# A change to a kernel

A Trainium2 kernel in Tile. Each change is traced through the code before it is run; then its result is given, and at the end why.

## The inputs

From the reference program:

~~~python
D_MODEL = 1024
BATCH = 1
SEQ = 512
DEPTH = 1
HEAD_DIM = 64
N_Q_HEADS = 8
N_KV_HEADS = 2
Q_PER_KV = N_Q_HEADS // N_KV_HEADS
ATTN_WIDTH = N_Q_HEADS * HEAD_DIM
KV_WIDTH = N_KV_HEADS * HEAD_DIM
WINDOW = 128
ATTN_BLOCK = WINDOW
ROPE_THETA = 10000.0
CONV_WIDTH = D_MODEL - ATTN_WIDTH
CONV_K = 3
IN_PROJ_WIDTH = ATTN_WIDTH + 2 * KV_WIDTH + 3 * CONV_WIDTH
SPLITS = (ATTN_WIDTH, ATTN_WIDTH + KV_WIDTH, ATTN_WIDTH + 2 * KV_WIDTH,
          ATTN_WIDTH + 2 * KV_WIDTH + CONV_WIDTH, ATTN_WIDTH + 2 * KV_WIDTH + 2 * CONV_WIDTH)
PEER_HEADS = 8
PEER_KEYS = 128
PEER_EXPERTS = PEER_KEYS * PEER_KEYS
PEER_TOPK = 16
PEER_QDIM = 256
PEER_HALF = PEER_QDIM // 2
PEER_CHUNK = 128
N_MOD = 6
EPS = 1e-6
NEG = -1e30
kernel_name = "hymba_swa_sink_shortconv_peer_adaln"
_drawn_inputs = setup_inputs
def setup_inputs(seed: int = 0) -> dict:
    key = jax.random.key(seed)
    ks = jax.random.split(key, 20)
    f32 = jnp.float32
    D = D_MODEL
    def nrm(k, shape, scale):
        return jax.random.normal(k, shape, f32) * scale
    return {
        "x": nrm(ks[0], (BATCH, SEQ, D), 1.0),
        "c": nrm(ks[1], (BATCH, D), 1.0),
        "positions": jnp.broadcast_to(jnp.arange(SEQ, dtype=jnp.int32)[None, :], (BATCH, SEQ)),
        "ada_w": nrm(ks[2], (DEPTH, D, N_MOD * D), 0.5 * D ** -0.5),
        "ada_b": nrm(ks[3], (DEPTH, N_MOD * D), 0.02),
        "norm1_g": 1.0 + nrm(ks[4], (DEPTH, D), 0.02),
        "w_in": nrm(ks[5], (DEPTH, D, IN_PROJ_WIDTH), D ** -0.5),
        "q_norm_g": 1.0 + nrm(ks[6], (DEPTH, HEAD_DIM), 0.02),
        "k_norm_g": 1.0 + nrm(ks[7], (DEPTH, HEAD_DIM), 0.02),
        "sinks": nrm(ks[8], (DEPTH, N_Q_HEADS), 0.5),
        "conv_w": nrm(ks[9], (DEPTH, CONV_K, CONV_WIDTH), CONV_K ** -0.5),
        "attn_out_g": 1.0 + nrm(ks[10], (DEPTH, ATTN_WIDTH), 0.02),
        "conv_out_g": 1.0 + nrm(ks[11], (DEPTH, CONV_WIDTH), 0.02),
        "w_out": nrm(ks[12], (DEPTH, D, D), D ** -0.5),
        "norm2_g": 1.0 + nrm(ks[13], (DEPTH, D), 0.02),
        "peer_wq": nrm(ks[14], (DEPTH, D, PEER_HEADS * PEER_QDIM), D ** -0.5),
        "peer_subkeys": nrm(ks[15], (DEPTH, PEER_HEADS, 2, PEER_KEYS, PEER_HALF), PEER_HALF ** -0.5),
        "peer_u": nrm(ks[16], (DEPTH, PEER_EXPERTS, D), D ** -0.5),
        "peer_v": nrm(ks[17], (DEPTH, PEER_EXPERTS, D), (PEER_HEADS * PEER_TOPK) ** -0.5),
    }
def setup_inputs(seed=0):
    import zlib
    import numpy as np
    out = dict(_drawn_inputs(seed))
    spreads = {}
    factors = {'norm1_g': 7.287,
     'q_norm_g': 8.0,
     'k_norm_g': 8.0,
     'sinks': 64.0,
     'attn_out_g': 8.0,
     'conv_out_g': 8.0,
     'norm2_g': 8.0,
     'peer_wq': 4.088,
     'peer_subkeys': 4.095,
     'peer_u': 4.596,
     'peer_v': 4.069}
    for name, (base, spread) in spreads.items():
        noise = np.random.default_rng([zlib.crc32(name.encode()), seed]).standard_normal(out[name].shape)
        drawn = base * np.exp(spread * noise) if base else spread * noise
        out[name] = __import__('jax').numpy.asarray(drawn.astype(out[name].dtype))
    for name, factor in factors.items():
        out[name] = (out[name] * factor).astype(out[name].dtype)
    return out
~~~

## The kernel

This version passes the check below. Parts that the changes do not touch are left out, as marked.

~~~python
import numpy as np
from contextlib import ExitStack
import concourse.bass as bass
import concourse.tile as tile
from concourse import mybir
F32 = mybir.dt.float32
F32R = mybir.dt.float32r
F16 = mybir.dt.float16
BF16 = mybir.dt.bfloat16
I32 = mybir.dt.int32
U32 = mybir.dt.uint32
AF = mybir.ActivationFunctionType
OP = mybir.AluOpType
X = mybir.AxisListType.X
PSUM = bass.MemoryType.PSUM
P = 128
T = 512
NCH = 4
D = 1024
DC = 8
ND = 3
TD = ND * P
HT = 32
TU = TD - HT
GT = T - TD
NEG = -1e30
EPS = 1e-6
NJ = 128
JG = 8
TB = 32
NB = TD // TB
GS = 32768.0
RING = 3
LOOK = 3
SPILL = 68
EARLY = 2
STB = 2
LD = 5
AHEAD = 7
LAST = 8
NR = 3
WHEN = (-1, 0, 2, 3)
PACE = (1.6, 4.4)
PLAN = ("q0 q1 k P2 M r0 V R P3 r1 q2 C00 r2 q3 T C01 M r3 M C02 A0 C10 M C11 A1 M C12 B0 C20 M M M A2 C21 B1 A3 "
        "C30 M C22 C31 C32 S B2 N B3 M M M")
SM = {}
_o = 0
for _n, _w in (("c", 8), ("ada_b", 48), ("n1g", 8), ("n2g", 8), ("qg", 1), ("kg", 1), ("ag", 4), ("cg", 4),
               ("cw", 12), ("sink", 8)):
    SM[_n] = (_o, _o + _w)
    _o += _w
NSM = _o
CS = {}
_o = 0
for _n, _w in (("ident", 128), ("iota", 128), ("invf", 1), ("blk", 128), ("perm", 128), ("mask", 256)):
    CS[_n] = (_o, _o + _w)
    _o += _w
NCS = _o
KEEP = 257
def constants():
    c = np.zeros((P, NCS), np.float32)
    r = np.arange(P)
    def put(name, a):
        c[:, CS[name][0]:CS[name][1]] = a
    put("ident", np.eye(P))
    put("blk", (r[:, None] // 64 == r[None, :] // 64))
    m = r[None, :]
    k = r[:, None]
    put("perm", np.where((m % 64 < 32) & (k == m + 32), -1.0, 0.0) + np.where((m % 64 >= 32) & (k == m - 32), 1.0, 0.0))
    kk = np.arange(256)[None, :]
    dist = r[:, None] + P - kk
    put("mask", np.where((dist >= 0) & (dist < P), 0.0, NEG))
    put("iota", np.broadcast_to(r[None, :], (P, P)))
    invf = (10000.0 ** -(np.arange(0, 64, 2) / 64.0)).astype(np.float32)
    put("invf", invf[r % 32][:, None])
    return c
def body(tc, p):
    nc = tc.nc
    es = ExitStack()
    def pool(name, bufs=1, **kw):
        st = ExitStack()
        return st.enter_context(tc.tile_pool(name=name, bufs=bufs, **kw)), st
    cp, cp_s = pool("cp")
    dp, dp_s = pool("dp", space=bass.MemoryType.DRAM)
    psm, psm_s = pool("psm", bufs=6, space=PSUM)
    psa, psa_s = pool("psa", bufs=2, space=PSUM)
    ld, ld_s = pool("ld")
    hl, hl_s = pool("hl")
    rt, rt_s = pool("rt", side="right")
    R2 = dict(tag="s2", bufs=3)
    tp, tp_s = pool("tp", side="right")
    T2 = dict(tag="t2", bufs=9)
    xp, xp_s = pool("xp", side="right")
    def bank(name):
        return psm.tile([P, 512], F32, tag="m", name=name)
    sm = cp.tile([P, NSM], F32, name="sm")
    nc.sync.dma_start(sm, p["small"])
    cst = cp.tile([P, KEEP], F32, name="cst")
    nc.sync.dma_start(cst, p["cst"][:, 0:KEEP])
    xT = xp.tile([P, DC, T], F32, name="xT")
    for k in range(0, DC, 2):
        nc.sync.dma_start(xT[:, k:k + 2, :], p["xT"][:, k:k + 2, :])
    def S(n, i=None, w=1):
        a, b = SM[n]
        return sm[:, a:b] if i is None else sm[:, a + i:a + i + w]
    def C(n):
        a, b = CS[n]
        return cst[:, a:b]
    ident = C("ident")
    ones = cp.tile([P, P], F32, name="ones")
    nc.vector.memset(ones, 1.0)
    eps = cp.tile([P, 1], F32, name="eps")
    nc.vector.memset(eps, EPS)
    eps64 = cp.tile([P, 1], F32, name="eps64")
    nc.vector.memset(eps64, 64 * EPS)
    iota1 = cp.tile([P, 32, 4], F16, name="iota1")
    nc.vector.tensor_copy(iota1.rearrange("p a b -> p (a b)"), C("iota"))
    iotaH = cp.tile([P, 8, 4], F16, name="iotaH")
    nc.vector.tensor_copy(iotaH, C("iota")[:, 0:P:16, None].to_broadcast([P, 8, 4]))
    iotaA = cp.tile([P, 16, 16], F16, name="iotaA")
    nc.vector.tensor_copy(iotaA, C("iota")[:, 0:16, None].to_broadcast([P, 16, 16]))
    mod = cp.tile([P, 48], F32, name="mod")
    s1 = cp.tile([P, 8], F32, name="s1")
    s2 = cp.tile([P, 8], F32, name="s2")
    csig = cp.tile([P, 8], F32, name="csig")
    ccol = cp.tile([P, 8], F32, name="ccol")
    nc.scalar.activation(csig, S("c"), AF.Exp, scale=-1.0)
    nc.vector.tensor_scalar_add(csig, csig, 1.0)
    nc.vector.reciprocal(csig, csig)
    nc.vector.tensor_mul(ccol, csig, S("c"))
    def rows_of(dst, cols):
        dg = ld.tile([P, 8, P], F32, tag="ld", bufs=LD, name="dg")
        nc.vector.tensor_mul(dg, ident[:, None, :].to_broadcast([P, 8, P]), cols[:, :, None].to_broadcast([P, 8, P]))
        for k in range(2):
            ps = psa.tile([P, 512], F32, tag="a", name="ro")
            nc.tensor.matmul(ps, ones, dg[:, 4 * k:4 * k + 4, :], start=True, stop=True)
            nc.scalar.activation(dst[:, k * 512:(k + 1) * 512], ps, AF.Copy)
    a1, a1_s = pool("a1")
    cact = a1.tile([P, D], F32, name="cact")
    rows_of(cact, ccol)
    cs2 = a1.tile([P, NCS - KEEP], F32, name="cs2")
    blk, perm, mask = (cs2[:, CS[n][0] - KEEP:CS[n][1] - KEEP] for n in ("blk", "perm", "mask"))
    mark = [None]
    def after(ins, mark):
        if mark is not None:
            tc.add_manual_dep(ins.ins, mark.ins.name, mybir.DependencyInfo(
                mybir.DependencyClass.Sync, mybir.DependencyReason.DATA), reason="pace")
    def split(h, l, f, by=nc.vector, when=None):
        nc.scalar.activation(h, f, AF.Copy)
        after(by.tensor_sub(l, f, h.bitcast(F32)), when)
    def load(src):
        raw = ld.tile([P, D], F32, tag="ld", bufs=LD, name="raw")
        nc.sync.dma_start(raw, src)
        return raw
    def parts(src, by=nc.vector, when=None):
        raw = load(src)
        h = hl.tile([P, D], F32R, tag="h", bufs=4, name="hi")
        l = hl.tile([P, D], F32R, tag="l", bufs=4, name="lo")
        split(h, l, raw, by, when)
        return h, l
    def weights_of(src, by=nc.vector, when=None):
        h, l = parts(src.rearrange("p a b -> p (a b)"), by, when)
        return (lambda k: h[:, k * P:(k + 1) * P]), (lambda k: l[:, k * P:(k + 1) * P])
    def mm3(ps, w, rh, rl, ks=range(DC), k0=0, k1=DC - 1):
        wh, wl = w
        for k in ks:
            nc.tensor.matmul(ps, wh(k), rh(k), start=(k == k0), stop=False)
            nc.tensor.matmul(ps, wh(k), rl(k), start=False, stop=False)
            mark[0] = nc.tensor.matmul(ps, wl(k), rh(k), start=False, stop=(k == k1))
    def ada(cols, mark=None):
        for b in cols:
            if mark is None:
                raw = load(p["ada"][b])
            else:
                raw = a1.tile([P, D], F32, tag="ada", bufs=2, name="ada")
                after(nc.sync.dma_start(raw, p["ada"][b]), mark)
            junk = rt.tile([P, D], BF16, name="junk", **R2)
            nc.vector.scalar_tensor_tensor(junk, raw, 1.0, cact, op0=OP.mult, op1=OP.mult,
                                           accum_out=mod[:, b:b + 1])
    def tmp(name):
        return tp.tile([P, T], F32, name=name, **T2)
    def squared(b, so_far=None):
        q = tmp("sq")
        nc.scalar.activation(q, b, AF.Square)
        if so_far is not None:
            nc.vector.tensor_add(q, q, so_far)
        return q
    def modulated(h, l, x, r, s, b):
        f = tmp("f")
        nc.vector.scalar_tensor_tensor(f, x, s, r, op0=OP.mult, op1=OP.mult)
        nc.scalar.activation(h, f, AF.Identity, bias=b)
        nc.vector.scalar_tensor_tensor(l, f, b, h.bitcast(F32), op0=OP.add, op1=OP.subtract)
        return f
    def square(ps, b, i, n, w=None):
        q = tmp("sq")
        nc.scalar.activation(q, b, AF.Square)
        nc.tensor.matmul(ps, ones if w is None else w, q, start=(i == 0), stop=(i == n - 1))
    def grouped(ps, q, first, last):
        for c in range(NCH):
            end = nc.tensor.matmul(ps[32 * c:32 * c + 32, 0:P], ones[:, 0:32], q[:, c * P:(c + 1) * P], start=first,
                                   stop=last)
        return end
    def grouped_root(ps, n):
        r = cp.tile([P, P], F32, tag="r", name="r", bufs=1)
        nc.scalar.activation(r, ps[:, 0:P], AF.Sqrt, scale=1.0 / n, bias=eps)
        nc.vector.reciprocal(r, r)
        return r
    spread_end = [None]
    def spread(r):
        ps = psa.tile([P, 512], F32, tag="a", name="rr")
        for c in range(NCH):
            spread_end[0] = nc.tensor.matmul(ps[:, c * P:(c + 1) * P], ident[:, 32 * c:32 * c + 1].to_broadcast([P, P]),
                                             r, start=True, stop=True)
        return ps
    def rstd(ps, n):
        r = tmp("rstd")
        nc.scalar.activation(r, ps, AF.Sqrt, scale=1.0 / n, bias=eps)
        nc.vector.reciprocal(r, r)
        return r
    modv = mod.rearrange("p (a k) -> p a k", a=6)
    adabv = S("ada_b").rearrange("p (a k) -> p a k", a=6)
    ps = bank("ss1")
    sq = None
    for k in range(DC):
        sq = squared(xT[:, k, :], sq)
    nc.tensor.matmul(ps, ones, sq, start=True, stop=True)
    r1 = rstd(ps, D)
    hH = a1.tile([P, DC, T], F32R, tag="hH", name="hH")
    hL = a1.tile([P, DC, T], F32R, tag="hL", name="hL")
    hh, hlo = (lambda k: hH[:, k, :]), (lambda k: hL[:, k, :])
    FIRST = (4, 5, 0, 1)
    pj, wj = {}, {}
    psr = [None]
    def ada_rows(r):
        if r % 2 == 0:
            psr[0] = psa.tile([P, 2, 2, P], F32, tag="a", name="psr")
        ps = psr[0][:, r % 2]
        for n in range(2):
            w = load(p["adaR"][r, n].rearrange("p a b -> p (a b)"))
            for i in range(4):
                kb = 4 * n + i
                nc.tensor.matmul(ps, ccol[:, kb:kb + 1].to_broadcast([P, P]), w[:, i * 256:(i + 1) * 256],
                                 start=(kb == 0), stop=(kb == DC - 1))
        return ps
    ORDER = (*range(DC - NR, DC), *range(DC - NR))
    def some_weights(m):
        for b, w in zip(FIRST, WHEN):
            if w == m:
                wj[b] = weights_of(p["w_in"][b])
    some_weights(-1)
    for m, k in enumerate(ORDER):
        if k < DC - NR:
            ada((k, 8 + k))
        else:
            ps = ada_rows(m)
            for q in range(2):
                pick = rt.tile([P, P], F32, tag="pick", name="pick", bufs=1)
                nc.vector.scalar_tensor_tensor(pick, ps[:, q, :], 1.0, ident, op0=OP.mult, op1=OP.mult,
                                               accum_out=modv[:, q, k:k + 1])
        nc.vector.tensor_add(modv[:, 0:2, k], modv[:, 0:2, k], adabv[:, 0:2, k])
        nc.vector.scalar_tensor_tensor(s1[:, k:k + 1], mod[:, 8 + k:9 + k], 1.0, S("n1g", k), op0=OP.add, op1=OP.mult)
        f = tmp("f")
        nc.vector.tensor_mul(f, xT[:, k, :], r1)
        nc.scalar.activation(f, f, AF.Identity, scale=s1[:, k:k + 1], bias=mod[:, k:k + 1])
        split(hH[:, k, :], hL[:, k, :], f)
        some_weights(m)
        if m == 4:
            nc.sync.dma_start(cs2, p["cst"][:, KEEP:])
    for b in FIRST:
        pj[b] = bank("pj")
    for k in ORDER:
        for b in FIRST:
            mm3(pj[b], wj[b], hh, hlo, [k], ORDER[0], ORDER[-1])
    pos = tmp("pos").bitcast(I32)
    nc.sync.dma_start(pos, p["pos"].partition_broadcast(P))
    cosT = a1.tile([P, T], F32, name="cosT")
    sinT = a1.tile([P, T], F32, name="sinT")
    ang = tmp("f")
    nc.vector.tensor_scalar_mul(ang, pos, C("invf"))
    nr = tmp("f2")
    MAGIC = 12582912.0
    nc.vector.tensor_scalar(nr, ang, float(1.0 / (2 * np.pi)), MAGIC, op0=OP.mult, op1=OP.add)
    nc.vector.tensor_scalar_sub(nr, nr, MAGIC)
    c1 = 6.28125
    c2 = float(np.float32(np.float16(2 * np.pi - c1)))
    c3 = float(np.float32(2 * np.pi - c1 - c2))
    for cc in (c1, c2, c3):
        nc.vector.scalar_tensor_tensor(ang, nr, -cc, ang, op0=OP.mult, op1=OP.add)
    nc.vector.tensor_scalar(ang, ang, 3.1415925, -3.1415925, op0=OP.min, op1=OP.max)
    nc.scalar.activation(sinT, ang, AF.Sin)
    nc.vector.scalar_tensor_tensor(nr, ang, -1.0, ang, op0=OP.mult, op1=OP.max)
    nc.vector.tensor_scalar(nr, nr, -1.0, float(np.pi / 2), op0=OP.mult, op1=OP.add)
    nc.scalar.activation(cosT, nr, AF.Sin)
    qT = a1.tile([P, 4, T], F32, name="qT")
    kT = a1.tile([P, T], F32, name="kT")
    vN = a1.tile([P, NCH, P], F32, name="vN")
    convT = a1.tile([P, 4, T], F32, name="convT")
    attnT = a1.tile([P, 4, T], F32, name="attnT")
    def proj(b):
        w = weights_of(p["w_in"][b])
        ps = bank("pj")
        mm3(ps, w, hh, hlo)
        return ps
    def qk0(ps):
        ss = bank("ss")
        square(ss, ps, 0, 1, blk)
        return ss
    ssq = psa.tile([P, NCH, 8], F32, tag="a", name="ssq")
    rq = a1.tile([P, NCH, 8], F32, name="rq")
    def q0(ps, b):
        qn = tmp("qn")
        nc.scalar.activation(qn, ps, AF.Identity, scale=S("qg"))
        q = tmp("sq")
        nc.scalar.activation(q, ps, AF.Square)
        for c in range(NCH):
            nc.tensor.matmul(ssq[:, c, b:b + 5:4], q[:, c * P:(c + 1) * P], blk[:, 0:65:64], start=True, stop=True)
        return qn
    def qk1(ps, ss, g):
        r = rstd(ss, 64)
        qn = tmp("qn")
        nc.vector.scalar_tensor_tensor(qn, ps, g, r, op0=OP.mult, op1=OP.mult)
        return qn
    def qk2(qn, dst):
        pr = bank("rot")
        nc.tensor.matmul(pr, perm, qn, start=True, stop=True)
        t2 = tmp("t2")
        nc.vector.tensor_mul(t2, pr, sinT)
        nc.vector.tensor_mul(qn, qn, cosT)
        nc.vector.tensor_add(dst, qn, t2)
    def attend1(n):
        k0 = 0 if n else P
        s = a1.tile([P, 8, 256], F32, tag="s", name="s", bufs=2)
        for b2 in range(2):
            pss = [bank("sc") for g in range(2)]
            for i in range(2):
                b = 2 * b2 + i
                for g, ps in enumerate(pss):
                    gp = slice(64 * g, 64 * g + 64)
                    nc.tensor.matmul(ps[:, i * 256 + k0:(i + 1) * 256], qT[gp, b, n * P:(n + 1) * P],
                                     kT[gp, (n - 1) * P + k0:(n + 1) * P], start=True, stop=True)
            for g, ps in enumerate(pss):
                for i in range(2):
                    h = 4 * g + 2 * b2 + i
                    nc.vector.scalar_tensor_tensor(s[:, h, k0:], ps[:, i * 256 + k0:(i + 1) * 256], rq[:, n, h:h + 1],
                                                   mask[:, k0:], op0=OP.mult, op1=OP.add)
        m = a1.tile([P, 8], F32, name="m", bufs=2)
        nc.vector.reduce_max(m, s[:, :, k0:], axis=X)
        nc.vector.tensor_max(m, m, S("sink"))
        nm = a1.tile([P, 8], F32, name="nm", bufs=2)
        nc.vector.tensor_scalar_mul(nm, m, -1.0)
        den = a1.tile([P, 8], F32, name="den", bufs=2)
        for h in range(8):
            nc.scalar.activation(s[:, h, k0:], s[:, h, k0:], AF.Exp, bias=nm[:, h:h + 1],
                                 accum_out=den[:, h:h + 1])
        es_ = a1.tile([P, 8], F32, name="es_", bufs=2)
        nc.vector.tensor_add(es_, S("sink"), nm)
        nc.scalar.activation(es_, es_, AF.Exp)
        nc.vector.tensor_add(den, den, es_)
        nc.vector.reciprocal(den, den)
        for h in range(8):
            nc.vector.tensor_scalar_mul(s[:, h, k0:], s[:, h, k0:], den[:, h:h + 1])
        return s
    def attend2(n, s):
        k0 = 0 if n else P
        po = bank("po")
        ptr, pT = {}, {}
        def turned(h):
            ptr = bank("pT")
            for kb in range(k0 // P, 2):
                nc.tensor.transpose(ptr[:, kb * P:(kb + 1) * P], s[:, h, kb * P:(kb + 1) * P], ident)
            pT[h] = a1.tile([P, 256], F32, tag="pT", name="pT", bufs=4)
            nc.scalar.activation(pT[h][:, k0:], ptr[:, k0:256], AF.Copy)
        def products(b):
            for kb in range(k0 // P, 2):
                for g in range(2):
                    gp = slice(64 * g, 64 * g + 64)
                    nc.tensor.matmul(po[gp, b * P:(b + 1) * P], vN[:, n - 1 + kb, gp],
                                     pT[b + 4 * g][:, kb * P:(kb + 1) * P], start=(kb == k0 // P), stop=(kb == 1))
        for b in range(4):
            turned(b)
            turned(b + 4)
            if b > 0:
                products(b - 1)
        products(3)
        nc.scalar.activation(attnT[:, :, n * P:(n + 1) * P], po.rearrange("p (a b) -> p a b", a=4), AF.Copy)
    cv = {}
    def conv(m, part):
        ps = proj(6 + 3 * m + part)
        if part == 0:
            cv[m] = tmp("cc")
            nc.scalar.activation(cv[m], ps, AF.Copy)
        elif part == 1:
            hb = a1.tile([P, T + 2], F32, tag="hb", name="hb", bufs=1)
            nc.vector.memset(hb[:, 0:2], 0.0)
            nc.vector.tensor_mul(hb[:, 2:], ps, cv[m])
            y = cv[m] = tmp("y")
            nc.vector.tensor_scalar_mul(y, hb[:, 0:T], S("cw", m))
            for k in (1, 2):
                nc.vector.scalar_tensor_tensor(y, hb[:, k:k + T], S("cw", 4 * k + m), y, op0=OP.mult, op1=OP.add)
        else:
            nc.vector.tensor_mul(convT[:, m, :], ps, cv.pop(m))
    rest = list(range(16, 48))
    def more_ada(n=2):
        ada(rest[:n], mark[0])
        del rest[:n]
    vT = tmp("vT")
    nc.scalar.activation(vT, pj[5], AF.Copy)
    kg = S("kg")
    def part_norm(ss, src, g, o):
        r = rstd(ss, 512)
        for k in range(4):
            f = tmp("f")
            nc.vector.scalar_tensor_tensor(f, src[:, k, :], S(g, k), r, op0=OP.mult, op1=OP.mult)
            split(mH[:, o + k, :], mL[:, o + k, :], f)
    py, wo = {}, {}
    mh, ml = (lambda k: mH[:, k, :]), (lambda k: mL[:, k, :])
    def out_half(b, half):
        if half == 0:
            wo[b] = weights_of(p["w_out"][b])
            py[b] = bank("py")
        mm3(py[b], wo[b], mh, ml, range(4 * half, 4 * half + 4))
    HEAD = 4
    sa, nq = {}, {}
    for step in PLAN.split():
        n = [int(x) for x in step[1:]]
        match step[0]:
            case "k":
                nk = qk1(pj[4], qk0(pj[4]), kg)
            case "q":
                nq[n[0]] = q0(pj[n[0]], n[0])
            case "P":
                pj[n[0]] = proj(n[0])
            case "V":
                pt = bank("vt")
                for c in range(NCH):
                    nc.tensor.transpose(pt[:, c * P:(c + 1) * P], vT[:, c * P:(c + 1) * P], ident)
                nc.scalar.activation(vN.rearrange("p a b -> p (a b)"), pt, AF.Copy)
            case "r":
                qk2(nq.pop(n[0]), qT[:, n[0], :])
            case "R":
                qk2(nk, kT)
            case "T":
                nc.scalar.activation(rq, ssq, AF.Sqrt, bias=eps64)
                nc.vector.reciprocal(rq, rq)
            case "A":
                sa[n[0]] = attend1(n[0])
            case "B":
                attend2(n[0], sa[n[0]])
            case "C":
                conv(*n)
            case "M":
                more_ada()
            case "S":
                ssc = bank("ssc")
                for k in range(4):
                    square(ssc, convT[:, k, :], k, 4)
            case "N":
                mH = a1.tile([P, DC, T], F32R, tag="hH", name="mH")
                mL = a1.tile([P, DC, T], F32R, tag="hL", name="mL")
                part_norm(ssc, convT, "cg", 0)
    ssa = bank("ssa")
    for k in range(4):
        square(ssa, attnT[:, k, :], k, 4)
    for b in range(HEAD):
        out_half(b, 0)
    part_norm(ssa, attnT, "ag", 4)
    ab = S("ada_b")
    nc.vector.tensor_add(mod[:, 16:24], mod[:, 16:24], ab[:, 16:24])
    x1s = dp.tile([NCH, P, D], F32, name="x1s")
    def turned(half, when, cs):
        out = []
        for c in cs:
            ps = bank("xt")
            for i in range(4):
                after(nc.tensor.transpose(ps[:, i * P:(i + 1) * P], xT[:, 4 * half + i, c * P:(c + 1) * P], ident),
                      when)
            out.append((half, c, ps))
        return out
    def stored(blocks, when, own=False):
        for half, c, ps in blocks:
            xn = rt.tile([P, 512], F32, name="xn", **R2) if own else tmp("xn")
            after(nc.scalar.activation(xn, ps, AF.Copy), when)
            nc.scalar.dma_start(x1s[c][:, half * 512:(half + 1) * 512], xn)
    nc.vector.tensor_add(mod[:, 24:40], mod[:, 24:40], ab[:, 24:40])
    nc.vector.scalar_tensor_tensor(s2, mod[:, 32:40], 1.0, S("n2g"), op0=OP.add, op1=OP.mult)
    ss2 = bank("ss2")
    sq = None
    for b in range(DC):
        if b >= HEAD:
            out_half(b, 0)
        out_half(b, 1)
        x = nc.vector.scalar_tensor_tensor(xT[:, b, :], py.pop(b), mod[:, 16 + b:17 + b], xT[:, b, :],
                                           op0=OP.mult, op1=OP.add)
        if b == DC - 2:
            x6 = x
        if 0 < b < DC - 1:
            sq = squared(xT[:, b - 1, :], sq)
        if b < 6:
            more_ada(3)
    some = turned(0, mark[0], range(2))
    sq = squared(xT[:, 6, :], sq)
    grouped(ss2, sq, True, False)
    end = grouped(ss2, squared(xT[:, 7, :]), False, True)
    some += turned(0, end, range(2, NCH))
    nc.vector.tensor_add(mod[:, 40:48], mod[:, 40:48], ab[:, 40:48])
    a1_s.close()
    pp, pp_s = pool("pp")
    h2H = pp.tile([P, DC, TU], F32R, name="h2H")
    h2L = pp.tile([P, DC, TU], F32R, name="h2L")
    slots = pp.tile([P, 5, TD], F16, name="slots")
    iT, jhT, jlT, g1T, g2T = (slots[:, k] for k in range(5))
    h2N = pp.tile([P, D], F32, name="h2N")
    hN = pp.tile([P, D], F32, name="hN")
    eH = pp.tile([P, HT], I32, name="eH")
    aH = pp.tile([P, HT], F32, name="aH")
    wN = pp.tile([P, P], F32, name="wN")
    sH = pp.tile([P, 16], F32, name="sH")[:, 0:1]
    nc.vector.memset(wN, 0.0)
    nc.vector.memset(sH, 1.0)
    up, up_s = pool("up")
    hx, hx_s = pool("hx")
    fH = hx.tile([P, DC, T], F32R, name="fH")
    fL = hx.tile([P, DC, T], F32R, name="fL")
    r2 = spread(grouped_root(ss2, D))
    stored(some, end)
    some = turned(1, spread_end[0], range(2))
    early = [(weights_of(p["wq"][b], when=x6 if b else None), bank("pq")) for b in range(EARLY)]
    for k in range(DC):
        modulated(fH[:, k, :], fL[:, k, :], xT[:, k, :], r2, s2[:, k:k + 1], mod[:, 24 + k:25 + k])
        for w, o in early:
            mm3(o, w, lambda k: fH[:, k, :], lambda k: fL[:, k, :], [k])
        if k == 0:
            first_piece = mark[0]
    begun = mark[0]
    stored(some, first_piece, True)
    stored(turned(1, first_piece, range(2, NCH)), first_piece, True)
    xp_s.close()
    tp_s.close()
    r4, r4_s = pool("r4", side="right")
    R4 = dict(tag="s4", bufs=6)
    rp, rp_s = pool("rp", side="right")
    Ad = dp.tile([SPILL // 2, P, 2, TU], F32, name="Ad")
    ring = {}
    lead = [0]
    ends = []
    free = [True]
    def first(by=nc.vector):
        j = lead[0]
        if j == NJ:
            return
        lead[0] += 1
        w = weights_of(p["uL"][j], by)
        ps = bank("pa")[:, 0:TU] if free[0] else psa.tile([P, TU], F32, tag="a", name="pa")
        mm3(ps, w, lambda k: h2H[:, k, :], lambda k: h2L[:, k, :])
        ends.append(mark[0])
        m, i = divmod(j, 2)
        if i == 0:
            ring[m] = up.tile([P, 2, TU], F32, name="sp", bufs=3) if j < SPILL else \
                rg.tile([P, 2, TU], F32, name="ge", bufs=RING)
        nc.scalar.activation(ring[m][:, i], ps, AF.Gelu_apprx_tanh)
        if i and j < SPILL:
            nc.sync.dma_start(Ad[m], ring.pop(m))
    def level1(sc, v, ids, mark=None):
        after(nc.vector.max(v[:, 0:8], sc), mark)
        nc.vector.max_index(ids[:, 0:8], v[:, 0:8], sc)
        rest = rt.tile([P, P], F32, tag="rest", name="rest", bufs=2)
        nc.vector.match_replace(rest, v[:, 0:8], sc, -3e38)
        nc.vector.max(v[:, 8:16], rest)
        nc.vector.max_index(ids[:, 8:16], v[:, 8:16], rest)
    def level2(h, n, R):
        cand = R["pool"].tile([P, n, 112], F32, tag=f"cand{n}", name="cand", bufs=1)
        V = R["V"][:, :, h]
        nc.vector.tensor_add(cand[:, :, 0:64].rearrange("p c (a b) -> p c a b", a=4),
                             V[:, :, 0, 0:4, None].to_broadcast([P, n, 4, 16]),
                             V[:, :, 1, None, :].to_broadcast([P, n, 4, 16]))
        nc.vector.tensor_add(cand[:, :, 64:112].rearrange("p c (a b) -> p c a b", a=12),
                             V[:, :, 0, 4:16, None].to_broadcast([P, n, 12, 4]),
                             V[:, :, 1, None, 0:4].to_broadcast([P, n, 12, 4]))
        pos = R["pos"]
        for c in range(n):
# ... lines 581 to 586 left out
    def lookup(n, R, hs=slice(0, 8)):
        pl, pos = R["pool"], R["pos"][:, :, hs]
        nh = hs.stop - hs.start
        def it(name, dt, tag):
            return pl.tile([P, n, nh, 16], dt, tag=f"{tag}{n}", name=name, bufs=1)
        def wide(name):
            return rt.tile([P, nh, 16, 16], F16, name=name, **R2) if n == 1 else \
                lk.tile([P, nh, 16, 16], F16, name=name, bufs=2 * ND if name == "ex" else 1)
        def expanded(c, q):
            x = wide("ex")
            nc.scalar.activation(x, R["I"][:, c, hs, q, :, None].to_broadcast([P, nh, 16, 16]), AF.Copy)
            return x
# ... lines 599 to 601 left out
        a, b = it("ra", F16, "ra"), it("rb", F16, "rb")
        nc.vector.scalar_tensor_tensor(a, p2, -12.0, p4, op0=OP.add, op1=OP.max)
        l12, b1 = it("l12", U32, "da"), it("rb1", F32, "db")
        nc.vector.tensor_single_scalar(l12, pos, 12, op=OP.bitwise_and)
        nc.vector.scalar_tensor_tensor(b1, pos, 64.0, l12, op0=OP.is_lt, op1=OP.mult)
        l2 = it("l2", U32, "da")
        nc.vector.tensor_single_scalar(l2, pos, 3, op=OP.bitwise_and)
# ... lines 609 to 623 left out
    def weights(n, R, mark=None):
        g = R["g"]
        v = R["v"]
        sh = [P, n, 8, 16]
        nc.vector.tensor_sub(g, v, v[:, :, :, 0:1].to_broadcast(sh))
        after(nc.scalar.activation(g, g, AF.Exp), mark)
        z = rt.tile([P, n, 8], F32, tag=f"z{n}", name="z", bufs=1)
        nc.vector.reduce_sum(z, g, axis=X)
        nc.vector.reciprocal(z, z)
        nc.vector.tensor_mul(g, g, z[:, :, :, None].to_broadcast(sh))
    def results(n, pl):
        R = {x: pl.tile([P, n, 8, 16], F32, tag=f"R{x}{n}", name=f"R{x}{n}") for x in "vijg"}
        R["V"] = pl.tile([P, n, 8, 2, 16], F32, tag=f"V{n}", name=f"V{n}")
        R["I"] = pl.tile([P, n, 8, 2, 16], U32, tag=f"I{n}", name=f"I{n}")
        R["pos"] = pl.tile([P, n, 8, 16], U32, tag=f"pos{n}", name=f"pos{n}")
        R["pool"] = pl
        return R
    Rd = results(ND, rp)
    scg = [r4.tile([P, 8, P], F32, name=f"scg{k}", **R4) for k in range(2)]
    def tmp(name):
        return rp.tile([P, T], F32, tag="t2", name=name, bufs=4)
    f2 = hx.tile([P, DC, 2 * P], F32, name="f2")
    def rows_turned(r):
        pg = [bank("pg0"), bank("pg1")]
        for k in range(DC):
            nc.tensor.transpose(pg[k // 4][:, (k % 4) * P:(k % 4 + 1) * P], f2[:, k, r * P:(r + 1) * P], ident)
        for k in range(2):
            nc.scalar.activation((hN, h2N)[r][:, k * 512:(k + 1) * 512], pg[k], AF.Copy)
    def query(hp):
        sk = rp.tile([P, P], F32, tag="sk", name="sk", bufs=3)
        if hp < EARLY:
            ps = early[hp][1]
        else:
            w = weights_of(p["wq"][hp], nc.gpsimd, {2: end, 3: begun}.get(hp))
            ps = bank("pq")
            mm3(ps, w, lambda k: fH[:, k, :], lambda k: fL[:, k, :])
        nc.sync.dma_start(sk, p["sk"][hp])
        qs = tmp("qs")
        nc.scalar.activation(qs, ps, AF.Copy)
        return qs, sk
    def scores(hp, qs, sk):
        h, q = divmod(hp, 2)
        pc = bank("psc")
        for c in range(NCH):
            nc.tensor.matmul(pc[:, c * P:(c + 1) * P], qs[:, c * P:(c + 1) * P], sk, start=True, stop=True)
        sc = tmp("scd")[:, 0:TD].rearrange("p (c k) -> p c k", c=ND)
        nc.scalar.activation(sc, pc[:, 0:TD].rearrange("p (c k) -> p c k", c=ND), AF.Copy)
        nc.scalar.activation(scg[hp // 8][:, hp % 8, :], pc[:, TD:T], AF.Copy)
        for c in range(ND):
            level1(sc[:, c, :], Rd["V"][:, c, h, q], Rd["I"][:, c, h, q])
        if q:
            level2(h, ND, Rd)
    last = None
    for hp in range(16):
        so_far = mark[0]
        now = query(hp)
        if last:
# ... lines 681 to 684 left out
            if hp in (5, 7, 9, 11):
                k = slice(hp - 5, hp - 3)
                sq = [P, 2, P // HT, HT]
                after(nc.gpsimd.tensor_add(f2[:, k, 0:P].rearrange("p k (q t) -> p k q t", t=HT),
                                           fH[:, k, None, TU:TD].bitcast(F32).to_broadcast(sq),
                                           fL[:, k, None, TU:TD].bitcast(F32).to_broadcast(sq)), so_far)
                after(nc.gpsimd.tensor_add(f2[:, k, P:], fH[:, k, TD:].bitcast(F32), fL[:, k, TD:].bitcast(F32)),
                      so_far)
# ... lines 693 to 701 left out
    done = []
    more = [False, []]
    def numbers(dst, R, c, ks=slice(0, P)):
        e = rt.tile([P, P], F32, tag="ef", name="ef", bufs=1)
        nc.vector.scalar_tensor_tensor(e[:, ks], R["j"][:, c].rearrange("p a b -> p (a b)")[:, ks], 128.0,
                                       R["i"][:, c].rearrange("p a b -> p (a b)")[:, ks], op0=OP.mult, op1=OP.add)
        nc.vector.tensor_copy(dst[:, ks], e[:, ks])
    def fetch(tab, e):
        more[0] = bool(more[1]) and not more[0]
        t = more[1][0].tile([P, D], F32, name="row2", bufs=4) if more[0] else r4.tile([P, D], F32, name="row", **R4)
        d = nc.gpsimd.indirect_dma_start(out=t, out_offset=None, in_=tab,
                                         in_offset=bass.IndirectOffsetOnAxis(ap=e, axis=0))
        if len(done) > 1:
            after(d, done.pop(0))
        return t
    def dot(a, t, h):
        junk = rt.tile([P, D], BF16, name="junk", **R2)
        return nc.vector.scalar_tensor_tensor(junk, t, 1.0, h, op0=OP.mult, op1=OP.mult, accum_out=a)
    held = [None, True]
    def last_dense():
        rows = []
# ... lines 723 to 734 left out
        m = rt.tile([P, 1], F32, tag="mH", name="mH", bufs=1)
        nc.vector.tensor_reduce(sH[P - HT:P], wN[P - HT:P, :], axis=X, op=OP.max, apply_absolute_value=True)
        nc.vector.tensor_scalar_max(sH[P - HT:P], sH[P - HT:P], 1e-30)
        nc.vector.reciprocal(m[P - HT:P], sH[P - HT:P])
# ... lines 739 to 741 left out
        gate_parts(slice(TU, TD), pt[:, P - HT:P])
    def gate_parts(cs, src):
        nc.scalar.activation(g1T[:, cs], src, AF.Copy, scale=GS)
        nc.vector.scalar_tensor_tensor(g2T[:, cs], src, GS, g1T[:, cs], op0=OP.mult, op1=OP.subtract)
    gN = pp.tile([P, P], F32, name="gN")
    def to_slots(c):
# ... lines 748 to 752 left out
        jI = rp.tile([P, P], I32, tag="jI", name="jI", bufs=ND)
        nc.scalar.activation(jI, pt[:, P:2 * P], AF.Copy)
        jl = rp.tile([P, P], I32, tag="jl", name="jl", bufs=ND)
# ... lines 756 to 761 left out
    for n, _ in enumerate(lookup(ND, Rd)):
        if n == 1:
            ei = rt.tile([P, P], I32, tag="rest", name="ei", bufs=2)
# ... lines 765 to 770 left out
        for k in range(LOOK):
# ... lines 772 to 778 left out
            if n == 2 * ND - 1 and k == 0:
                to_slots(0)
                held[1] = False
    for k in range(3):
        first()
# ... lines 784 to 786 left out
    def route(Rg, ei, heads):
        for h in heads:
            for q in range(2):
                level1(scg[h // 4][:, (2 * h + q) % 8, :], Rg["V"][:, 0, h, q], Rg["I"][:, 0, h, q], ends[-3])
                yield 1.4
            level2(h, 1, Rg)
            yield 1.9
        for _ in lookup(1, Rg, slice(heads.start, heads.stop)):
            yield 2.5
        numbers(ei, Rg, 0, slice(16 * heads.start, 16 * heads.stop))
    def gathered():
        Rg = results(1, rg)
        ei = rg.tile([P, P], I32, name="eG")
        av = rg.tile([P, P], F32, name="av")
# ... lines 801 to 804 left out
        def row(k, known=2 * P):
            while len(rows) < min(k + 1 + AHEAD, known):
                q, i = divmod(len(rows), P)
                rows.append(fetch(vR if q else p["uR"], ei[:, i:i + 1]))
            t, rows[k] = rows[k], None
            return t
        routed = False
        while len(rows) < AHEAD:
            rows.append(fetch(p["uR"], ei[:, len(rows):len(rows) + 1]))
        first_row = ends[-12]
        yield 2.5
        for k in range(P):
# ... lines 817 to 820 left out
            if not routed:
# ... lines 822 to 824 left out
                if k == P // 2 - 1:
                    for x in others:
                        yield x
                    routed = True
        weights(1, Rg, mark[0])
        nc.scalar.activation(av, av, AF.Gelu_apprx_tanh)
        nc.vector.tensor_mul(av, av, Rg["g"].rearrange("p c a b -> p (c a b)"))
        ga = r4.tile([P, D], F32, name="ga", **R4)
        for k in range(P):
# ... lines 834 to 836 left out
            else:
                nc.vector.scalar_tensor_tensor(ga, t, av[:, k:k + 1], ga, op0=OP.mult, op1=OP.add)
            yield 1.3
        total[0] = ga
    acc = {}
    Gd = dp.tile([NB, P, NJ, TB], F32, name="Gd")
    stage, low = [None], [None]
    def build(bt):
        if bt % 2 == 0:
            t2 = slice(bt * 16, (bt + 2) * 16)
            x = gb.tile([P, 5, 32, 4], F16, name="x", bufs=1)
            nc.scalar.activation(x, slots[:, :, t2, None].to_broadcast([P, 5, 32, 4]), AF.Copy)
            H = gb.tile([P, 32, 8, 4], F16, name="H", bufs=1)
            L, L1 = [gb.tile([P, 32, 4, 4], F16, name=n, bufs=1) for n in ("L", "L1")]
# ... lines 851 to 861 left out
        A, B1, B2 = [gb.tile([P, 16, P], F16, name=n, bufs=2) for n in ("A", "B1", "B2")]
# ... lines 863 to 865 left out
        sh = [P, 16, 8, 4, 4]
        for B, L in ((B1, L1), (B2, L2)):
            nc.vector.tensor_mul(B.rearrange("p t (h a b) -> p t h a b", h=8, a=4),
                                 H[:, ts, :, None, :].to_broadcast(sh), L[:, ts, None].to_broadcast(sh))
        if bt % 2 == 0:
            stage[0] = gb.tile([P, NJ, TB], F32, tag="st", name="st", bufs=STB)
        for b in range(4):
            ps = bank("gps")
            for t in range(4):
                o = ps[:, t * P:(t + 1) * P]
                nc.tensor.matmul(o, A[:, 4 * b + t], B1[:, 4 * b + t], start=True, stop=False)
                nc.tensor.matmul(o, A[:, 4 * b + t], B2[:, 4 * b + t], start=False, stop=True)
            t0 = (bt % 2) * 16 + b * 4
            nc.scalar.activation(stage[0][:, :, t0:t0 + 4], ps.rearrange("p (t j) -> p j t", t=4), AF.Copy,
# ... lines 880 to 882 left out
    def gated(m):
        if 2 * m < SPILL:
            a = up.tile([P, 2, TU], F32, name="sp", bufs=3)
# ... lines 886 to 889 left out
        if j == 0:
            G[0] = dn.tile([P, NB, JG, TB], F32, tag="G", name="G", bufs=2)
            nc.sync.dma_start(G[0], Gd[:, :, 2 * m:2 * m + JG, :].rearrange("b p j t -> p b j t"))
        g = G[0][:, :, j:j + 2, :].rearrange("p b j t -> p j b t")
        w = dn.tile([P, 2, TD], F32, tag="w", name="w", bufs=2)
# ... lines 895 to 899 left out
        wh = dn.tile([P, 2, TD], F32R, tag="wwh", name="wwh", bufs=2)
        wl = dn.tile([P, 2, TD], F32R, tag="wwl", name="wwl", bufs=2)
        split(wh, wl, w)
        return [(wh[:, i], wl[:, i]) for i in range(2)]
    def second(js, ws):
        ops = [(*w, *parts(p["vL"][j])) for j, w in zip(js, ws)]
        for c, hf in [(c, hf) for hf in range(2) for c in range(ND)] if len(js) == 1 else \
# ... lines 907 to 909 left out
            for j, (wh, wl, vh, vl) in zip(js, ops):
                if j == 0:
                    acc[c, hf] = bank(f"o{c}{hf}")
                o = acc[c, hf]
                nc.tensor.matmul(o, wh[:, cs], vh[:, hs], start=(j == 0), stop=False)
                nc.tensor.matmul(o, wh[:, cs], vl[:, hs], start=False, stop=False)
                last = nc.tensor.matmul(o, wl[:, cs], vh[:, hs], start=False, stop=(j == NJ - 1))
        mark[0] = last
        done.append(last)
        del done[:-2]
    def load_x1(c):
        x1 = r4.tile([P, D], F32, name="x1", **R4)
        nc.sync.dma_start(x1, x1s[c])
        return x1
    def finish(c, halves, x1):
        for k, o in enumerate(halves):
            hs = slice(k * 512, (k + 1) * 512)
            f = rt.tile([P, 512], F32, name="fo", **R2)
            if c == ND - 1:
                nc.vector.scalar_tensor_tensor(f, o, sH, gate2[:, hs], op0=OP.mult, op1=OP.mult)
            else:
                nc.vector.tensor_mul(f, o, gate2[:, hs])
            nc.vector.tensor_add(x1[:, hs], f, x1[:, hs])
            nc.sync.dma_start(p["out"][c * P:(c + 1) * P, hs], x1[:, hs])
    gb, gb_s = pool("gb")
    free[0] = False
    total = [None]
    gth = gathered()
# ... lines 938 to 961 left out
    G = [None]
    for j in range(0, NJ, 2):
# ... lines 964 to 974 left out
        if j == NJ - 4:
            for _ in gth:
                pass
            gate2 = r4.tile([P, D], F32, name="gate2", **R4)
            rows_of(gate2, mod[:, 40:48])
            finish(ND, [total[0][:, 0:512], total[0][:, 512:1024]], load_x1(ND))
            x1 = [load_x1(c) for c in range(ND)]
# ... lines 982 to 985 left out
def layout(i):
    f = {k: np.asarray(v) for k, v in i.items()}
    def rows(w):
        k, n = w.shape
        return np.ascontiguousarray(w.reshape(k // P, P, n // P, P).transpose(2, 1, 0, 3))
    def cols(v):
        return v.reshape(-1, P).T
    heads = np.concatenate([np.r_[64 * b:64 * b + 64, 64 * (b + 4):64 * (b + 4) + 64] for b in range(4)])
    A, KV = 512, 128
# ... lines 995 to 1001 left out
    sm = np.concatenate([
        cols(f["c"][0]), cols(f["ada_b"][0]), cols(f["norm1_g"][0]), cols(f["norm2_g"][0]),
        np.tile(f["q_norm_g"][0], 2)[:, None], np.tile(f["k_norm_g"][0], 2)[:, None],
        cols(f["attn_out_g"][0][heads]), cols(f["conv_out_g"][0]),
        cols(f["conv_w"][0].reshape(-1)), np.tile(f["sinks"], (P, 1)),
# ... lines 1007 to 1025 left out
def kernel(**inputs):
    import concourse.bacc as bacc
    from concourse.bass_utils import run_bass_kernel_spmd
    arrays = layout(inputs)
    nc = bacc.Bacc("TRN2", target_bir_lowering=False, num_devices=1)
    p = {k: nc.dram_tensor(f"in_{k}", a.shape, mybir.dt.from_np(a.dtype), kind="ExternalInput").ap()
         for k, a in arrays.items()}
    p["out"] = nc.dram_tensor("out_0", (T, D), F32, kind="ExternalOutput").ap()
    with tile.TileContext(nc) as tc:
        body(tc, p)
    r = run_bass_kernel_spmd(nc, [{f"in_{k}": a for k, a in arrays.items()}], core_ids=[0])
    return r.results[0]["out_0"].reshape(1, T, D)
~~~

## The check

Each version is built for the chip and then run in the instruction-level simulator with its race detector on. The run must end, and the outputs must be finite and agree with the reference within bounds. A version can fail by a data race, a semaphore race, a deadlock, NaN or inf, wrong values, a read of memory that it has not written, or a refusal by the build. The simulator fills memory that was never written with NaN and refuses most reads of bytes that still belong to an earlier tile. Tile gives a tile its slot at its first write; tiles of one tag take their slots in the order in which the code first writes them, while other ready work may be reordered; a deadlock over slots is found when the kernel is built. The race detector takes semaphore waits and drains, with what follows from them, as order. Queue order serves between TensorE's matmuls and transposes, except in the row-tile case below; on another engine it does not order a compute instruction's write after an earlier compute instruction's read, whatever the distance. It also counts as data races, when nothing orders them, two engines on one PSUM bank and 32-partition quadrant, reads included; two matmuls from different row tiles of one tiling mode into one bank and quadrant; and two Pool instructions in which different Q7 cores both read or both write the same 16 partitions, the cores being counted from each operand's start partition. A wait on an engine's compute instruction covers its earlier compute instructions. Most reads of SBUF or PSUM bytes last written under another tensor's name are refused, padding included.

## Change 1, to the kernel above

~~~diff
--- before.py
+++ after.py
@@ -41,8 +41,8 @@
 NR = 3
 WHEN = (-1, 0, 2, 3)
 PACE = (1.6, 4.4)
-PLAN = ("q0 q1 k P2 M r0 V R P3 r1 q2 C00 r2 q3 T C01 M r3 M C02 A0 C10 M C11 A1 M C12 B0 C20 M M M A2 C21 B1 A3 "
-        "C30 M C22 C31 C32 S B2 N B3 M M M")
+PLAN = ("q0 q1 k P2 M r0 V R P3 M r1 q2 C00 M r2 q3 T C01 M r3 M C02 A0 C10 M C11 A1 M C12 B0 C20 M M M A2 C21 B1 A3 "
+        "C30 M C22 C31 C32 S B2 N B3")
 SM = {}
 _o = 0
 for _n, _w in (("c", 8), ("ada_b", 48), ("n1g", 8), ("n2g", 8), ("qg", 1), ("kg", 1), ("ag", 4), ("cg", 4),
@@ -201,7 +201,7 @@
                                    stop=last)
         return end
     def grouped_root(ps, n):
-        r = cp.tile([P, P], F32, tag="r", name="r", bufs=1)
+        r = cp.tile([P, P], F32, tag="r", name="r", bufs=2)
         nc.scalar.activation(r, ps[:, 0:P], AF.Sqrt, scale=1.0 / n, bias=eps)
         nc.vector.reciprocal(r, r)
         return r
@@ -399,6 +399,8 @@
                 nc.vector.scalar_tensor_tensor(y, hb[:, k:k + T], S("cw", 4 * k + m), y, op0=OP.mult, op1=OP.add)
         else:
             nc.vector.tensor_mul(convT[:, m, :], ps, cv.pop(m))
+            if m < 3:
+                cv["sq"] = squared(convT[:, m, :], cv.get("sq"))
     rest = list(range(16, 48))
     def more_ada(n=2):
         ada(rest[:n], mark[0])
@@ -406,8 +408,7 @@
     vT = tmp("vT")
     nc.scalar.activation(vT, pj[5], AF.Copy)
     kg = S("kg")
-    def part_norm(ss, src, g, o):
-        r = rstd(ss, 512)
+    def part_norm(r, src, g, o):
         for k in range(4):
             f = tmp("f")
             nc.vector.scalar_tensor_tensor(f, src[:, k, :], S(g, k), r, op0=OP.mult, op1=OP.mult)
@@ -452,18 +453,26 @@
                 more_ada()
             case "S":
                 ssc = bank("ssc")
-                for k in range(4):
-                    square(ssc, convT[:, k, :], k, 4)
+                grouped(ssc, cv["sq"], True, False)
+                grouped(ssc, squared(convT[:, 3, :]), False, True)
+                rc = grouped_root(ssc, 512)
             case "N":
                 mH = a1.tile([P, DC, T], F32R, tag="hH", name="mH")
                 mL = a1.tile([P, DC, T], F32R, tag="hL", name="mL")
-                part_norm(ssc, convT, "cg", 0)
+                part_norm(spread(rc), convT, "cg", 0)
+    out_half(0, 0)
+    sq = None
+    for k in range(4):
+        sq = squared(attnT[:, k, :], sq)
+    out_half(1, 0)
     ssa = bank("ssa")
-    for k in range(4):
-        square(ssa, attnT[:, k, :], k, 4)
-    for b in range(HEAD):
+    grouped(ssa, sq, True, True)
+    ra = grouped_root(ssa, 512)
+    out_half(2, 0)
+    ra = spread(ra)
+    for b in range(3, HEAD):
         out_half(b, 0)
-    part_norm(ssa, attnT, "ag", 4)
+    part_norm(ra, attnT, "ag", 4)
     ab = S("ada_b")
     nc.vector.tensor_add(mod[:, 16:24], mod[:, 16:24], ab[:, 16:24])
     x1s = dp.tile([NCH, P, D], F32, name="x1s")
~~~

### Trace

1. The diff, hunk by hunk.
   - `PLAN`: an `M` is added after `P3` and another after `C00`. The three closing `M` after `B3` are removed. `M` runs `more_ada()`, which fills columns of `mod` from `rest`.
   - `grouped_root`: tag `r` in `cp` goes from 1 to 2 slots, each 512 B per partition.
   - `conv`: after part 2, for m < 3, `cv["sq"]` gets a running sum of squares (tag `t2`, 9 slots).
   - `part_norm`: takes `r` as an argument and no longer calls `rstd`.
   - `S`: two `grouped` calls into bank `ssc`, then `grouped_root`.
   - `N`: `spread(rc)` into a `psa` bank, then `part_norm`.
   - Tail: `out_half(0..3, 0)` is interleaved with the attention squares, `grouped`, `grouped_root` and `spread`.

2. Operand legality of `part_norm(spread(rc), ...)`. The op is `scalar_tensor_tensor(f, src[:, k, :], S(g, k), r, ...)`. `src` is `convT` or `attnT` in SBUF, the scalar is in `sm`, and `r` is now a PSUM tile. The Trainium skill's PSUM page allows a VectorE instruction at most one tensor input from PSUM, and there is exactly one. The shape is [128, 512] on both sides. This closes.

3. Does the grouped sum give the same number? `grouped` writes `ps[32*c:32*c+32, 0:P]` from `q[:, c*P:(c+1)*P]` with weights `ones[:, 0:32]`. For c=0 rows 0-31 hold the column sums of tokens 0-127; for c=3 rows 96-127 hold tokens 384-511. For `ssc`, the first call has start=True, stop=False, and the second start=False, stop=True.
   The PSUM page gives the clearing per bank and written quadrant, so the c=1 start does not disturb quadrant 0. The second call adds. All 128 rows of columns 0:128 are written before `grouped_root` reads `ps[:, 0:P]`.
   `spread` then selects row 32c of `r` through a broadcast column of `ident`, giving r[32c, t] on all partitions at columns c*128+t. This is the wanted layout, with n=512.

4. Which squares enter `ssc`? C02 stores sq(convT0), C12 adds sq(convT1), and C22 adds sq(convT2). C32 is skipped by `m < 3`. `S` comes after C32 and adds `squared(convT[:, 3, :])`. That makes four parts, each once. `cv.pop(m)` uses integer keys and never touches `"sq"`. The attention side sums k=0..3 with True, True. This closes.

5. Could the held `cv["sq"]` exhaust `t2`? From C02 to C12 the code allocates cc1, y1 and the new sq. From C12 to C22 it allocates cc2, y2, cc3 and sq. From C22 to `S` it allocates y3 and sq. At most four allocations separate a square from its last reader, against 9 slots, so even strict rotation does not wait on itself. The removed `rstd` tiles lower the demand.

6. PSUM slots. `ssq` occupies a `psa` bank until `T`, long before `N`. `spread(rc)` is read by four VectorE ops in `N`. `spread(ra)` may use the other bank. The later `r2` spread waits only for earlier readers.
   In `psm`, the tail holds py0, py1, ssa, py2 and py3, five of six. `ssa` is freed after the square root. `ss2` is first written only after the `DC` loop, in which the py banks are popped one by one. No cycle appears.

7. Names and weights. `out_half(0, 0)` reads `mH[:, 0:4]`, which `N` writes through `part_norm(..., 0)`. Four held weight pairs fit `bufs=4` in tags `h` and `l`; no other user of those tags falls between. Tag `r` has two slots for rc, ra and the later `ss2` root. The third reuses rc's slot after its spread matmuls, by a tracked release. This closes.

8. The `PLAN` counts. `rest = list(range(16, 48))` and each `M` takes n=2 columns. How many are filled when the plan ends?
   - Before: one after P2, one after C01, one after r3, one after C10, one after A1, three after C20, one after C30, three after B3. That is 12, so 24 columns, 16 to 39.
   - After: P2, P3, C00, C01, r3, C10, A1 (7), three after C20 (10), one after C30 (11). That is 11, so 22 columns, 16 to 37.
   The first `M` takes 16, 17; the sixth takes 26, 27; the eleventh takes 36, 37.

9. Who needs 38 and 39, and when? After the plan come `tensor_add(mod[:, 16:24], ...)`, which is covered, and then, before the `for b in range(DC)` loop, `nc.vector.tensor_add(mod[:, 24:40], mod[:, 24:40], ab[:, 24:40])`. Its input includes columns 38 and 39. The old count of 24 columns ends exactly at 39; the new count ends at 37.

10. Is there another writer of those two columns earlier? The `ORDER` loop writes columns 0-15 only: `ada((k, 8 + k))` with k < 5, and `modv[:, q, k:k + 1]` with q in 0, 1. `mod = cp.tile([P, 48], ...)` has no memset. The next calls are `more_ada(3)` inside the loop at b=0, taking 38, 39, 40. In program order these follow the add, and Tile's dependency tracking keeps the accumulator writes after the overlapping read and write. Reordering of ready work cannot bring them forward.

11. The consequences. The add reads two columns of `mod` that no instruction has written. `s2` is computed before the loop from `mod[:, 32:40]`, so s2 columns 6 and 7 come from the unwritten values, which the simulator fills with NaN. `modulated` would carry them into `fH` and `fL` for k=6, 7. The later `ada` writes arrive after `s2` is formed and would also lack `ada_b`.

12. The remaining loop supply. Ten columns are left, taken 3, 3, 3, 1 over b=0..3, so 40-47 are complete before `tensor_add(mod[:, 40:48], ...)`. Only 38 and 39 are late.

13. Weighing. The norm rewrite closes in arithmetic, slots and banks. The column count does not close, and it fails on every schedule because program order itself puts the read first. The forecast is a read of never-written memory at the `mod[:, 24:40]` add. NaN in `s2` is the same fault seen one step later, and ranks second as a label.

Verdict before the run: it reads memory that it has not written, or goes out of bounds (chance of passing: 3 in 100).

### Result

The version read memory that it had not written, or went out of bounds.

~~~text
RuntimeError: Attempt to read data for sbuf tensor mod_102 (id: 15) accessed memory that's partially uninitialized
~~~

## Trying a fix

Steps 8 to 10 of the trace found this fault. The tensor `mod_102` in the message is `mod`: eleven `M` steps fill columns 16 to 37, so `tensor_add(mod[:, 24:40], ...)` reads 38 and 39 unwritten. A twelfth `M`, after `C22`, supplies both and keeps the plan's end free of them.

~~~diff
--- before.py
+++ after.py
@@ -43,5 +43,5 @@
 PACE = (1.6, 4.4)
 PLAN = ("q0 q1 k P2 M r0 V R P3 M r1 q2 C00 M r2 q3 T C01 M r3 M C02 A0 C10 M C11 A1 M C12 B0 C20 M M M A2 C21 B1 A3 "
-        "C30 M C22 C31 C32 S B2 N B3")
+        "C30 M C22 M C31 C32 S B2 N B3")
 SM = {}
 _o = 0
~~~

Twelve steps of two columns fill 16 to 39 before the add. The loop then takes 40 to 47 as 3, 3 and 2. The added step only reuses the two `ada` slots and the `s2` ring, with `mark[0]` at a `C22` matmul issued earlier, so no cycle is expected. The remaining risk is a fault of the regrouped norms, hidden so far by the stopped run, in slots, banks or values. Chance of passing: 92 in 100.

The patched version passed the check.

The pass confirms that a twelfth `M` closes the gap, and that no further fault of the regrouped norms shows in the simulator; the patched version was not run on a chip. The patch cures the fault and gives up no part of the norm rewrite or the empty plan end after `B3`. The other two slice adds, `mod[:, 16:24]` and `mod[:, 40:48]`, need no mending. The run does not single out `C22` as the place for the step.

## Why change 1 failed

The rule is in the code: each column of `mod` needs a writer before a read, because `mod` has no memset. The instruction that read too early is `nc.vector.tensor_add(mod[:, 24:40], mod[:, 24:40], ab[:, 24:40])`: it is the first read of columns 38 and 39, and the `s2` op reads what it writes. Before the change, the three `M` after `B3` protected it.

A chip would be harmed, by the code's own data flow: `s2` columns 6 and 7 would be formed from leftover SBUF bytes, and the later writes would not correct `s2`.

The trace in hindsight. Step 8 decided it with its counts, and step 9 tied them to the add that reads up to column 39. Step 10 excluded another early writer, and step 11 followed the gap to `s2` columns 6 and 7. Steps 8 to 11 hold. The norm rewrite of steps 2 to 7 stays untouched by the repair and passes in the patched version, so those doubts close for the simulator only. No deciding step rested on left-out lines.

To carry over. When a change adds and removes steps of a plan that fills a buffer a few columns at a time, count the columns filled before each slice read, and compare the last index with the slice's end.
